# A change to a kernel

A Trainium2 kernel in raw Bass for eight cores. Each change is traced through the code before it is run; then its result is given, and at the end why.

## The inputs

From the reference program:

~~~python
D_MODEL = 1024
BATCH = 8
SEQ = 4096
DEPTH = 1
DA_HEADS = 4
DA_V_DIM = D_MODEL // (2 * DA_HEADS)
DA_HEAD_DIM = DA_V_DIM // 2
A_QK = DA_HEADS * 2 * DA_HEAD_DIM
A_V = DA_HEADS * DA_V_DIM
Q_BLOCK = 128
GLA_HEADS = 4
GLA_DV = D_MODEL // (2 * GLA_HEADS)
GLA_DK = GLA_DV // 2
B_QK = GLA_HEADS * GLA_DK
B_V = GLA_HEADS * GLA_DV
GLA_GATE_RANK = 16
GLA_TAU = 16.0
GLA_CHUNK = 64
RMS_EPS = 1e-6
SPLITS = (A_QK, A_QK, A_V, A_V,
          B_QK, B_QK, B_V, B_V, GLA_GATE_RANK,
          D_MODEL, D_MODEL)
D_IN = sum(SPLITS)
kernel_name = 'hybrid_diffattn_gla_gated_merge'
def setup_inputs(seed: int = 0) -> dict:
    key = jax.random.key(seed)
    ks = jax.random.split(key, 16)
    L = DEPTH
    nrm = jax.random.normal
    f32 = jnp.float32
    return {
        'x': nrm(ks[0], (BATCH, SEQ, D_MODEL), f32),
        'g_pre': 1.0 + 0.05 * nrm(ks[1], (L, D_MODEL), f32),
        'w_in': nrm(ks[2], (L, D_MODEL, D_IN), f32) * D_MODEL ** -0.5,
        'lam_q1': 0.1 * nrm(ks[3], (L, DA_HEAD_DIM), f32),
        'lam_k1': 0.1 * nrm(ks[4], (L, DA_HEAD_DIM), f32),
        'lam_q2': 0.1 * nrm(ks[5], (L, DA_HEAD_DIM), f32),
        'lam_k2': 0.1 * nrm(ks[6], (L, DA_HEAD_DIM), f32),
        'g_sub_a': 1.0 + 0.05 * nrm(ks[7], (L, DA_V_DIM), f32),
        'w_alpha': nrm(ks[8], (L, GLA_GATE_RANK, B_QK), f32) * GLA_GATE_RANK ** -0.5,
        'b_alpha': 0.1 * nrm(ks[9], (L, B_QK), f32),
        'g_sub_b': 1.0 + 0.05 * nrm(ks[10], (L, GLA_DV), f32),
        'w_up_a': nrm(ks[11], (L, A_V, D_MODEL), f32) * A_V ** -0.5,
        'w_up_b': nrm(ks[12], (L, B_V, D_MODEL), f32) * B_V ** -0.5,
        'w_out': nrm(ks[13], (L, D_MODEL, D_MODEL), f32) * D_MODEL ** -0.5,
        'g_post': 1.0 + 0.05 * nrm(ks[14], (L, D_MODEL), f32),
    }
~~~

## The kernel

This version passes the check below. Parts that the changes do not touch are left out, as marked.

~~~python
import math
from contextlib import ExitStack
import numpy as np
import ml_dtypes
import concourse.bass as bass
import concourse.mybir as mybir
from concourse.bass_utils import run_bass_kernel_spmd
F32 = mybir.dt.float32
BF16 = mybir.dt.bfloat16
AF = mybir.ActivationFunctionType
ALU = mybir.AluOpType
AX = mybir.AxisListType
S = 4096
D = 1024
T = 512
NT = S // T
DIN = 5648
EPS = 1e-6
LAM_INIT = 0.8 - 0.6 * math.exp(-0.3 * 0)
SLOPES = [2.0 ** (-8.0 * (h + 1) / 4) for h in range(4)]
C_QA, C_KA, C_VA, C_ZA, C_QB, C_VB, C_ZB, C_LR, C_GA, C_GB = 0, 512, 1024, 1536, 2048, 2560, 3072, 3584, 3600, 4624
W_QA, W_KA, W_VA, W_ZA, W_QK, W_VB, W_ZB, W_G, W_U, W_O = 0, 1, 2, 3, 4, 5, 6, 7, 11, 13
PLAIN_COL = {W_QA: C_QA, W_KA: C_KA, W_VA: C_VA, W_ZA: C_ZA, W_QK: C_QB, W_VB: C_VB, W_ZB: C_ZB}
NCHUNK = 15
EXP_SHIFT = 20.0
NORM_LIMIT = 134.0
ROUNDS = 12
TURN_X = lambda t: t >= 2
TURN_K = lambda t: t >= 1
TURN_B = lambda t: t >= 1
TURN_A = lambda t: 1 <= t < NT - 1
REACH = [int((104.0 + 2 * 137.0 / 8 + 127 * s) / (128 * s)) for s in SLOPES]
ENGS = ("pe", "act", "dve", "pool", "sp")
SEM_LAT = 0.15
DMA_US = {1 << 20: 3.25, 1 << 19: 1.8, 1 << 18: 1.05}
class _Buf:
    __slots__ = ("pool", "seq", "i", "users", "left", "before")
    def __init__(self, pool, seq):
        self.pool = pool
        self.seq = seq
        self.i = None
        self.users = []
        self.left = 0
        self.before = ()
class _Op:
    __slots__ = ("eng", "alts", "fn", "deps", "bufs", "is_dma", "sem", "val", "needs_inc", "prio", "idx", "mode", "atom", "table",
                 "stream", "pre", "nleft", "succ", "start", "fin", "ready", "nbytes", "due", "heirs")
class _Prog:
    def __init__(self, due=None):
        self.due = due
        self.ops = []
        self.last_writer = {}
        self.readers = {}
        self.stream = None
        self.work = {}
        self.early_key = None
        self.pools, self.fifo, self.made, self.given, self.base, self.limit = {}, {}, {}, {}, {}, {}
    def pool(self, name, n, fifo=True, early=0):
        self.pools[name] = [None] * (n + early)
        self.base[name] = n
        self.limit[name] = None
        self.fifo[name] = fifo
        self.made[name] = 0
        self.given[name] = 0
    def close(self, name):
        self.limit[name] = self.made[name]
    def at(self, *stream):
        self.stream = stream
    def buf(self, pool):
        self.made[pool] += 1
        return _Buf(pool, self.made[pool] - 1)
    def op(self, alts, fn, reads=(), writes=(), dma=None, nbytes=0, mode=None, atom=None, claim=(), after=(), table=None):
        o = _Op()
        o.alts, o.fn, o.eng = alts, fn, None
        o.is_dma, o.nbytes = dma is not None, nbytes
        o.sem, o.val, o.needs_inc = dma, 0, o.is_dma
        o.idx, o.mode, o.atom, o.table = len(self.ops), mode, atom, table
        o.stream = self.stream
        o.prio = self.work.get(o.stream, 0.0)
        if "pe" in alts:
            self.work[o.stream] = o.prio + alts["pe"][0]
        o.succ, o.start, o.fin, o.ready, o.heirs = [], 0.0, 0.0, 0.0, []
        o.due = None if self.due is None else self.due[o.idx]
        deps = {}
        for k in reads:
            w = self.last_writer.get(k)
            if w is not None:
                deps[w.idx] = (w, 0)
        for k in writes:
            for r in self.readers.get(k, ()):
                deps.setdefault(r.idx, (r, 1))
            w = self.last_writer.get(k)
            if w is not None and deps.get(w.idx, (w, 9))[1] != 0:
                deps[w.idx] = (w, 2)
        deps.pop(o.idx, None)
        o.deps = list(deps.values())
        pre = {}
        for k in after:
            for r in self.readers.get(k, ()):
                pre[r.idx] = r
            w = self.last_writer.get(k)
            if w is not None:
                pre[w.idx] = w
        o.pre = [r for i, r in pre.items() if i not in deps]
        o.bufs = []
        if self.early_key is not None and any(
                isinstance(b, _Buf) and b.pool in ("w", "xa", "hb") for b in [k[0] if isinstance(k, tuple) else k for k in list(reads) + list(writes)]):
            self.readers.setdefault("vxdone", []).append(o)
            self.readers.setdefault("xrdone", []).append(o)
            self.readers.setdefault("ytdone", []).append(o)
        for k in list(reads) + list(writes) + list(claim):
            b = k[0] if isinstance(k, tuple) else k
            if isinstance(b, _Buf) and b not in o.bufs:
                o.bufs.append(b)
                b.users.append(o)
                b.left += 1
        for k in reads:
            self.readers.setdefault(k, []).append(o)
        for k in writes:
            self.last_writer[k] = o
            self.readers[k] = []
        self.ops.append(o)
        return o
    def schedule(self):
        ops = self.ops
        free = dict.fromkeys(ENGS, 0.0)
        avail = {e: [] for e in ENGS}
        pools = self.pools
        dma_free = 0.0
        lock = None
        lock_left = 0
        pe_mode = table = None
        atoms = {}
        for o in ops:
            b, e = o.stream[:2]
            o.prio = b + (e - b) * o.prio / max(self.work.get(o.stream, 0.0), 0.01)
            o.nleft = len(o.deps) + len(o.pre)
            for d, _ in o.deps:
                d.succ.append(o)
            for d in o.pre:
                d.succ.append(o)
            if o.atom is not None:
                atoms[o.atom] = atoms.get(o.atom, 0) + 1
        for o in ops:
            if o.nleft == 0:
                for e in o.alts:
                    avail[e].append(o)
        order = []
        def place(pool):
            best, bt = None, 0.0
            late = self.limit[pool] is not None and self.given[pool] >= self.limit[pool]
            for i, b in enumerate(pools[pool][:self.base[pool]] if late else pools[pool]):
                if b is None:
                    return i, 0.0
                if b.left == 0:
                    t = max(u.fin for u in b.users) + SEM_LAT
                    if best is None or t < bt:
                        best, bt = i, t
            return best, bt
        while len(order) < len(ops):
            best = None
            placed = {}
            for e in ENGS:
                ef = free[e]
                for o in avail[e]:
                    if e == "pe" and lock is not None and o.atom != lock:
                        continue
                    st = o.ready if o.ready > ef else ef
                    if best is not None and st > best[0]:
                        continue
                    if len(o.alts) > 1 and any(max(o.ready, free[a]) + o.alts[a][0] < st + o.alts[e][0] for a in o.alts):
                        continue
                    ok = True
                    for b in o.bufs:
                        if b.i is None:
                            if self.fifo[b.pool] and b.seq != self.given[b.pool]:
                                ok = False
                                break
                            if b.pool not in placed:
                                placed[b.pool] = place(b.pool)
                            i, t = placed[b.pool]
                            if i is None:
                                ok = False
                                break
                            st = max(st, t)
                        else:
                            for u in b.before:
                                if u.fin + SEM_LAT > st:
                                    st = u.fin + SEM_LAT
                    if not ok:
                        continue
                    key = (st, o.prio if e == "pe" or o.due is None else o.due, o.idx)
                    if best is None or key < best[:3]:
                        best = (*key, o, e)
            if best is None: self.report(avail)
            assert best is not None, ("stuck", len(order), [(e, [x.idx for x in avail[e]][:5]) for e in ENGS])
            st, _, _, o, e = best
            for b in o.bufs:
                if b.i is None:
                    i, _t = place(b.pool)
                    old = pools[b.pool][i]
                    b.before = list(old.users) if old is not None else ()
                    b.i = i
                    pools[b.pool][i] = b
                    self.given[b.pool] += 1
                if b.before:
                    o.deps.extend((u, 1) for u in b.before)
                    for u in b.before:
                        u.heirs.append(o)
                b.left -= 1
            for a in o.alts:
                avail[a].remove(o)
            occ, tail = o.alts[e]
            if e == "pe" and o.mode != pe_mode:
                st += 0.1
                pe_mode = o.mode
            if e == "act" and o.table is not None and o.table != table:
                st += 1.29
                table = o.table
            o.eng, o.start = e, st
            free[e] = st + occ
            if o.is_dma:
                dma_free = max(dma_free, free[e]) + DMA_US.get(o.nbytes, o.nbytes / 290e3)
                o.fin = dma_free + 2.4
            else:
                o.fin = free[e] + tail
            if e == "pe" and o.atom is not None:
                if lock is None:
                    lock, lock_left = o.atom, atoms[o.atom]
                lock_left -= 1
                if lock_left == 0:
                    lock = None
            order.append(o)
            for s in o.succ:
                s.nleft -= 1
                if s.nleft == 0:
                    r = 0.0
                    for d, _ in s.deps:
                        if d.eng == "pe" and "pe" in s.alts:
                            t = d.start
                        elif "pe" in s.alts:
# ... lines 242 to 246 left out
                    for a in s.alts:
                        avail[a].append(s)
        self.ops = order
        self.span = max(o.fin for o in order)
    def needs(self):
        due = {}
        end = self.span
        for o in reversed(self.ops):
            d = end
            for s in o.succ + o.heirs:
                lag = 0.11 if "pe" in s.alts else SEM_LAT
                d = min(d, (s.start if s.eng == "pe" else due[s.idx]) - lag)
            occ, tail = o.alts[o.eng]
            due[o.idx] = d - (o.fin - o.start)
        return due
    def report(self, avail):
        for nm, bs in self.pools.items():
            print(nm, [(b.seq, b.left, b.users[0].idx) if b else None for b in bs], "given", self.given[nm])
        for e in ENGS:
            for x in avail[e][:5]:
                print(e, x.idx, [(b.pool, b.seq, b.i) for b in x.bufs])
    def bodies(self, sem_of):
        ops = self.ops
        def waits(o, d, kind):
            if d.is_dma or d.eng != o.eng:
                return True
            return o.eng in ("act", "dve", "pool")
        for o in ops:
            for d, kind in o.deps:
                if not d.is_dma and waits(o, d, kind):
                    d.needs_inc = True
        cnt = dict.fromkeys(ENGS, 0)
        dcnt = {}
        for o in ops:
            if o.is_dma:
                name = o.sem()
                dcnt[name] = dcnt.get(name, 0) + 16
# ... lines 284 to 290 left out
        for n, o in enumerate(ops):
            kn = known[o.eng]
            need = []
            for d in sorted((d for d, kind in o.deps if waits(o, d, kind)), key=lambda d: -at_issue[d.idx][0]):
                if kn.get(id(d.sem), 0) >= d.val:
                    continue
                need.append((d.sem, d.val))
                for k, v in at_issue[d.idx][1].items():
                    if kn.get(k, 0) < v:
# ... lines 300 to 303 left out
        def make(eng_name):
            my_ops = [o for o in ops if o.eng == eng_name]
            def body(e, finish=False):
                for o in my_ops[-1:] if finish else my_ops[:-1] if eng_name == "sp" else my_ops:
                    need = {}
                    for sem, v in waits_of[o.idx]:
                        need[id(sem)] = (sem, max(v, need.get(id(sem), (None, 0))[1]))
                    for sem, v in need.values():
                        e.wait_ge(sem, v)
                    ins = o.fn(e)
                    if o.needs_inc and ins is not None:
                        ins.then_inc(o.sem, 16 if o.is_dma else 1)
            return body
        return {eng_name: make(eng_name) for eng_name in ENGS}
def _pe(n):
    return {"pe": (max(n / 2400.0 + 0.0025, 0.025), 0.17)}
def _dve(n, rate=1.0, scalars=0):
    return (0.068 + 0.06 * scalars + n / rate / 960.0, 0.095)
def _act(n, psum=False):
    return ((0.051 if psum else 0.093) + n / 1200.0, 0.115)
def _pool(n):
    return (0.25 + n / 350.0, 0.05)
def _build(ntiles=NT):
    nc = bass.Bass("TRN2", target_bir_lowering=False, dynamic_dma_scratch_size=1024)
    def din(name, shape, dt=F32):
        return nc.dram_tensor(name, shape, dt, kind="ExternalInput").ap()
# ... lines 330 to 341 left out
    out = nc.dram_tensor("out", [S, D], F32, kind="ExternalOutput").ap()
    wsc = nc.dram_tensor("wsc", [NCHUNK, 128, 4096], BF16).ap()
    with ExitStack() as es:
        def SB(name, shape, dt):
            return es.enter_context(nc.sbuf_tensor("sb_" + name, shape, dt))
        def PSM(name, shape, dt):
            return es.enter_context(nc.psum_tensor("ps_" + name, shape, dt))
        KT = SB("KT", [128, 4, S], BF16)
        V = SB("V", [128, 4 * NT, 4, 130], BF16)
        NW = 3
        NWX = 2
# ... lines 353 to 356 left out
        xr = [SB(f"xr{i}", [128, 1024], F32) for i in range(2)]
        xa = [SB(f"xa{i}", [128, 1024], F32) for i in range(2)] + xr
        hT = [SB(f"hT{i}", [128, 8, T], BF16) for i in range(2)]
        QT = [SB(f"QT{i}", [128, 4, T], BF16) for i in range(2)]
# ... lines 361 to 365 left out
        yT = SB("yT", [128, 8, T], BF16)
        hb = [SB(f"hb{i}", [128, 1024], BF16) for i in range(2)] + [yT[:, 2 * i:2 * i + 2, :].rearrange("p a b -> p (a b)") for i in range(4)]
        NTMP = 5
        tmp = [SB(f"tmp{i}", [128, T], F32) for i in range(NTMP)]
        gl = SB("gl", [128, 2, T], F32)
        cum = SB("cum", [128, 2, T], F32)
        qtT = SB("qtT", [128, 2, 2, T], BF16)
        ktT = SB("ktT", [128, 2, T], BF16)
# ... lines 374 to 382 left out
        NPT = 4
        PT = [SB(f"PT{i}", [128, 2, T], BF16) for i in range(NPT)]
        NO = 4
        oaf = [SB(f"oaf{i}", [128, 128], F32) for i in range(NO)]
        otmp = [SB(f"otmp{i}", [128, 128], F32) for i in range(2)]
        junk = SB("junk", [128, 2, T], BF16)
        junkd = SB("junkd", [128, T], BF16)
        ident = SB("ident", [128, 128], BF16)
        tri4 = SB("tri4", [128, T], BF16)
# ... lines 392 to 400 left out
        NST = 4
        statA, statF, statB, statE = ([SB(f"stat{c}{i}", [128, 12], F32) for i in range(NST)] for c in "AFBE")
        lamv = tmp[0][:, 0:256]
        lamt = tmp[0][:, 256:384]
        wlr_st = tmp[1][:, 0:128].rearrange("p (kc c) -> p kc c", kc=8)
        walpha_st = tmp[1][:, 128:384]
        NSTG = 8
# ... lines 408 to 416 left out
        NPG = 2
        pg = [PSM(f"pg{i}", [128, 512], F32) for i in range(NPG)]
        def program(tag, near, due=None, dry=False):
            P = _Prog(due)
            for nm, n in (("pg", NPG), ("w", NW), ("xa", 2), ("xr", 2), ("hb", 2), ("tmp", NTMP), ("PT", NPT), ("oaf", NO), ("otmp", 2),
                          ("statA", NST), ("statF", NST), ("statB", NST), ("statE", NST), ("stg", NSTG), ("gatedB", 2)):
                P.pool(nm, n, nm not in ("pg", "tmp"), {"w": NWX, "xa": 2, "hb": 4}.get(nm, 0))
            sems = {}
            def sem_of(name):
                if name not in sems:
                    sems[name] = es.enter_context(nc.semaphore(f"s{tag}_{name}"))
                return sems[name]
            if not dry:
                for nm in ENGS:
                    sem_of(nm)
                for nm in ([f"cst{i}" for i in range(12)] + [f"stg{i}" for i in range(NSTG)] + [f"wld{i}" for i in range(NW + NWX)] + [f"wst{i}" for i in range(NW + NWX)]
                           + [f"xa{i}" for i in range(4)] + [f"xr{i}" for i in range(2)] + [f"sxr{i}" for i in range(2)] + [f"sxa{i}" for i in range(2)] + ["ko0", "ko1", "sy0", "sy1"]
                           + [f"th{i}" for i in range(6)] + ["tk0", "tk1", "tb0", "tb1"] + [f"ta{i}" for i in range(4)]):
                    sem_of(nm)
            def ptr(b):
                return pg[b.i][:, :].bitcast(BF16).rearrange("p (n c) -> p n c", c=128)
            def load(fn_out, src, sem, writes, nbytes, reads=()):
                return P.op({"sp": (0.38, 0.0)}, lambda e: e.dma_start(out=fn_out(), in_=src), reads=reads, writes=writes, dma=sem,
                            nbytes=nbytes)
# ... lines 441 to 448 left out
                def fn(e):
                    if e is nc.scalar:
                        return e.activation(out=out_f(), in_=in_f(), func=AF.Copy)
                    return e.tensor_copy(out=out_f(), in_=in_f())
                return P.op(alts, fn, reads=reads, writes=writes)
            def turn(out_f, in_f, reads, writes, sem, nbytes):
                return P.op({"sp": (0.6, 0.0)}, lambda e: e.dma_start_transpose(out=out_f(), in_=in_f()), reads=reads, writes=writes, dma=sem,
                            nbytes=2 * nbytes - 1)
            def mm(out_f, lhsT, rhs, start, stop, n, reads, writes, mode="full", atom=None, claim=(), after=(), **kw):
                lf = lhsT if callable(lhsT) else (lambda: lhsT)
                rf = rhs if callable(rhs) else (lambda: rhs)
                return P.op(_pe(n), lambda e: e.matmul(out=out_f(), lhsT=lf(), rhs=rf(), start=start, stop=stop, **kw),
                            reads=reads, writes=writes, mode=mode, atom=atom, claim=claim, after=after)
            def transpose(out_f, in_f, reads, writes, after=()):
                return P.op(_pe(128), lambda e: e.transpose(out=out_f(), in_=in_f(), identity=ident[:]), reads=list(reads) + ["ident"],
                            writes=writes, mode="full", after=after)
# ... lines 465 to 478 left out
            def small(eng, n, fn, reads, writes):
                return P.op({eng: _pool(n) if eng == "pool" else (_act(n) if eng == "act" else _dve(n))}, fn, reads=reads, writes=writes)
# ... lines 481 to 493 left out
            def v_ef(half):
                for par in range(2):
                    vv = V[:, half * 2 * NT:(half + 1) * 2 * NT, :, 128].rearrange("p (g two) h -> p g two h", two=2)[:, :, par, :]
                    small("dve", 64, lambda e, vv=vv, par=par: e.tensor_copy(out=vv, in_=eft[:, par * 4:par * 4 + 4].unsqueeze(1).to_broadcast([128, NT, 4])),
                          ["eft"], [f"Vef{half}{par}"] + (["vxdone"] if half else []))
# ... lines 499 to 520 left out
            def fill(t):
                P.at(t, t + 1, "fill")
            converted = set()
            WB = [-0.2] * 3 + [0.5] * 4 + [1.5] * 8
            def piece(w, k, c, src, rearr, scale, skey):
                b = P.buf("stg")
                P.op({"sp": (0.38, 0.0)}, lambda e: e.dma_start(out=stg[b.i] if rearr is None else stg[b.i].rearrange("p (a c) -> p a c", a=rearr), in_=src),
                     writes=[b], dma=lambda: f"stg{b.i}", nbytes=262144, claim=[w])
                def fn(e):
                    dst = wbuf[w.i][:, k * 512:(k + 1) * 512]
                    if e is nc.scalar:
                        return e.activation(out=dst, in_=stg[b.i], func=AF.Copy, scale=scale)
                    return e.tensor_scalar(out=dst, in0=stg[b.i], scalar1=scale, scalar2=None, op0=ALU.mult)
                P.op({"dve": _dve(512, 2.0, 1), "act": (0.6, 0.115), "pool": (1.7, 0.05)}, fn, reads=[b, "stgdone"] + skey, writes=[(w, k)])
            def acquire(c):
# ... lines 536 to 557 left out
                if c <= W_VA:
                    held.append((c, w))
                else:
                    store(c, w)
                return w
            held = []
            def store(c, w, gate=()):
                keep, P.stream = P.stream, (WB[c], WB[c] + 1)
                P.op({"sp": (0.38, 0.0)}, lambda e: e.dma_start(out=wsc[c], in_=wbuf[w.i][:, :]), reads=[(w, k) for k in range(8)] + list(gate),
                     writes=[f"wsc{c}"], dma=lambda: f"wst{w.i}", nbytes=1 << 20)
                P.stream = keep
            def group(b, n, reads, lhs, rhs, count=512, claim=(), after=(), out_f=None, last=(), mode="full"):
                for kc in range(n):
                    mm(out_f or (lambda: pg[b.i][:, :]), lambda kc=kc: lhs(kc), lambda kc=kc: rhs(kc), kc == 0, kc == n - 1, count,
                       reads if kc in (0, n - 1) else [], [b] + (list(last) if kc == n - 1 else []), mode=mode, claim=claim if kc == 0 else (),
                       after=after if kc == 0 else ())
            def wk(w):
                return [(w, k) for k in range(8)]
            def fm(w, t, col, b, claim=(), after=(), last=()):
                group(b, 8, wk(w) + [f"hT{t % 2}_{s}" for s in range(4)], lambda kc: wbuf[w.i][:, kc * 512 + col:kc * 512 + col + 128],
                      lambda kc: hT[t % 2][:, kc, :], claim=claim, after=after, last=last)
            def tm(w, t, s, b, claim=(), after=()):
                group(b, 8, wk(w) + [f"hT{t % 2}_{s}"], lambda kc: hT[t % 2][:, kc, s * 128:(s + 1) * 128],
                      lambda kc: wbuf[w.i][:, kc * 512:(kc + 1) * 512], claim=claim, after=after)
            def stage_a(t, gate=()):
                P.at(t - 0.6, t - 0.15, "a") if t > 1 else P.at((-2, -0.5)[t], (-1, -0.3)[t], "a")
                for s in range(4):
                    g = 4 * t + s
                    xb, h, st = P.buf("xa"), P.buf("hb"), P.buf("statA")
                    load(lambda xb=xb: xa[xb.i][:], x[g * 128:(g + 1) * 128, :], lambda xb=xb: f"xa{xb.i}", [xb], 524288,
                         reads=[f"gates{t - 2}"] if t >= 2 else list(gate))
                    P.op({"act": (1.04, 0.02)}, lambda e, xb=xb, h=h, st=st: e.activation(out=hb[h.i][:, :], in_=xa[xb.i][:], func=AF.Square,
                                                                                               accum_out=statA[st.i][:, 0:1]),
                         reads=[xb], writes=[h, st])
                    P.op({"dve": _dve(1)}, lambda e, st=st: e.tensor_scalar(out=statA[st.i][:, 1:2], in0=statA[st.i][:, 0:1], scalar1=1.0 / D, scalar2=EPS,
                                                                           op0=ALU.mult, op1=ALU.add), reads=[st], writes=[(st, 1)])
                    P.op({"pool": (0.45, 0.1)}, lambda e, st=st: e.tensor_tensor(out=statA[st.i][:, 2:3], in0=statA[st.i][:, 1:2], in1=mhalf[:, 0:1], op=ALU.pow),
                         reads=[(st, 1), "mhalf"], writes=[(st, 2)])
                    P.op({"dve": _dve(1024, 2.0, 1)}, lambda e, xb=xb, h=h, st=st: e.tensor_scalar(out=hb[h.i][:, :], in0=xa[xb.i][:], scalar1=statA[st.i][:, 2:3],
                                                                                           scalar2=None, op0=ALU.mult),
                         reads=[xb, (st, 2)], writes=[h])
                    if TURN_X(t):
                        turn(lambda s=s: hT[t % 2][:, :, s * 128:(s + 1) * 128], lambda h=h: hb[h.i][:, :], [h], [f"hT{t % 2}_{s}"],
                             lambda h=h: f"th{h.i}", 262144)
                        continue
                    b = P.buf("pg")
                    for kc in range(8):
                        transpose(lambda kc=kc, b=b: ptr(b)[:, kc, :], lambda kc=kc, h=h: hb[h.i][:, kc * 128:(kc + 1) * 128], [h], [b],
                                  after=[f"hT{t % 2}_{s}"])
                    copy(lambda t=t, s=s: hT[t % 2][:, :, s * 128:(s + 1) * 128], lambda b=b: ptr(b), [b], [f"hT{t % 2}_{s}"], 1024, bf_in=True)
            def silu(w, t, s, dst, key):
                b, z = P.buf("pg"), P.buf("tmp")
                tm(w, t, s, b, claim=[z], after=[f"{key}{s}"])
                P.op({"act": _act(512, True)}, lambda e: e.activation(out=tmp[z.i][:], in_=pg[b.i][:], func=AF.Tanh, scale=0.5), table="tanh", reads=[b], writes=[z])
                P.op({"dve": _dve(512)}, lambda e: e.scalar_tensor_tensor(out=dst[:, s, :], in0=tmp[z.i][:], scalar=1.0, in1=pg[b.i][:], op0=ALU.add,
                                                                         op1=ALU.mult), reads=[b, z], writes=[f"{key}{s}"])
            def b_qa(w, t):
                for j in range(4):
                    b = P.buf("pg")
                    fm(w, t, j * 128, b, after=[f"QT{t % 2}_{j}"])
                    copy(lambda j=j: QT[t % 2][:, j, :], lambda b=b: pg[b.i][:], [b], [f"QT{t % 2}_{j}"], 512)
            def b_ka(w, t):
                for j in range(4):
                    b = P.buf("pg")
                    fm(w, t, j * 128, b)
                    copy(lambda j=j: KT[:, j, t * T:(t + 1) * T], lambda b=b: pg[b.i][:], [b], [f"KT{j}_{t}"] + (["stgdone"] if t == 4 else []), 512)
            def b_va(w, t):
                if t == 4:
                    v_ef(1)
                for s in range(4):
                    b = P.buf("pg")
                    tm(w, t, s, b)
                    v_out(4 * t + s, lambda b=b: pg[b.i][:], b)
            def v_out(g, src, key):
                P.op({"dve": _dve(512)}, lambda e: e.tensor_tensor(
                    out=V[:, g, :, 0:128], in0=src().rearrange("p (h c) -> p h c", h=4),
                    in1=eft[:, (g % 2) * 4:(g % 2) * 4 + 4].unsqueeze(2).to_broadcast([128, 4, 128]), op=ALU.mult),
                    reads=[key, "eft", f"Vef{g // (2 * NT)}{g % 2}"], writes=[f"V{g}"])
# ... lines 636 to 666 left out
            def opening(ws):
                for i, c in enumerate((W_QA, W_KA, W_VA)):
                    w = acquire(c)
                    ws.append(w)
                    if i == 1:
                        pgs = [P.buf("pg") for _ in range(2)]
# ... lines 673 to 694 left out
            def stage_batt(t, ws):
                for i, (c, f) in enumerate(((W_QA, b_qa), (W_KA, b_ka), (W_VA, b_va))):
                    if i == len(ws):
                        ws.append(acquire(c))
                    f(ws[i], t)
                if near:
                    keep = P.stream
                    norms(t)
                    if t == ntiles - 1:
                        decide(t)
                    P.stream = keep
            def stage_za(t):
                w = acquire(W_ZA)
                for s in range(4):
                    silu(w, t, s, szA, "szA")
            def stage_glaproj(t):
# ... lines 711 to 733 left out
                for c in range(2):
                    P.op({"dve": (1.12, 0.095)}, lambda e, c=c: e.tensor_tensor_scan(out=cum[:, c, :], data0=rmask[:, :], data1=gl[:, c, :], initial=0.0,
                                                                               op0=ALU.mult, op1=ALU.add), reads=[f"gl{c}", "rmask"], writes=[f"cum{c}"])
                P.op({"act": _act(1024)}, lambda e: e.activation(out=gl[:, :, :], in_=cum[:, :, :], func=AF.Exp, scale=-1.0 / 16.0),
                     reads=["cum0", "cum1"], writes=["gl0", "gl1"])
                P.op({"act": _act(1024)}, lambda e: e.activation(out=cum[:, :, :], in_=cum[:, :, :], func=AF.Exp, scale=1.0 / 16.0),
                     reads=["cum0", "cum1"], writes=["cum0", "cum1"])
                P.op({"dve": _dve(8)}, lambda e: e.tensor_copy(out=eblast[:], in_=gl[:, :, :].rearrange("p c (s j) -> p c s j", j=128)[:, :, :, 127]),
# ... lines 742 to 752 left out
                for c in range(2):
                    b = P.buf("pg")
                    fm(w, t, 256 + c * 128, b, after=[f"ktT{c}", f"cum{c}"])
                    P.op({"dve": _dve(512)}, lambda e, c=c, b=b: e.tensor_tensor(out=ktT[:, c, :], in0=pg[b.i][:], in1=cum[:, c, :], op=ALU.mult),
                         reads=[b, f"cum{c}"], writes=[f"ktT{c}"])
                P.at(*{ntiles - 1: (t + 0.3, t + 0.35), 1: (t + 0.2, t + 0.25)}.get(t, (t + 0.7, t + 0.75)), "k")
                if TURN_K(t):
# ... lines 760 to 762 left out
                for s in range(0 if TURN_K(t) else 4):
                    for c in range(2):
                        transpose(lambda s=s, c=c, b=b: ptr(b)[:, s * 2 + c, :], lambda s=s, c=c: ktT[:, c, s * 128:(s + 1) * 128],
                                  ["ktT0", "ktT1"], [b], after=["khat0", "khat1"])
                if not TURN_K(t):
                    copy(lambda: khat[:].rearrange("p s c k -> p (s c) k"), lambda b=b: ptr(b), [b], ["khat0", "khat1"], 1024, bf_in=True)
                fill(t)
                w = acquire(W_ZB)
                for s in range(4):
                    silu(w, t, s, szB, "szB")
            def gb_home(t):
                if t == ntiles - 1 and ntiles > 1:
                    return QT[(t + 1) % 2], "gbL", [f"QT{(t + 1) % 2}_{h}" for h in range(4)]
                return gbT, "gbT", []
            def stage_gla(t):
                gbh, gbk, gbw = gb_home(t)
                P.at(*{ntiles - 1: (t + 0.35, t + 0.8), 0: (t + 0.75, t + 1.2)}.get(t, (t + 0.75, t + 1)), "c")
                for s in range(4):
                    sl = slice(s * 128, (s + 1) * 128)
                    bA = P.buf("pg")
                    for c in range(2):
                        mm(lambda c=c, bA=bA: pg[bA.i][:, c * 256:(c + 1) * 256], ktT[:, c, sl], qtT[:, c, :, sl], True, True, 256,
                           [f"ktT{c}", f"qtT{c}"], [bA], after=["ATs"])
                    P.op({"dve": _dve(512)}, lambda e, bA=bA: e.tensor_tensor(out=ATs[:], in0=pg[bA.i][:], in1=tri4[:], op=ALU.mult), reads=[bA, "tri4"],
                         writes=["ATs"])
                    bS = P.buf("pg")
                    for c in range(2):
                        mm(lambda c=c, bS=bS: pg[bS.i][:, c * 256:(c + 1) * 256], khat[:, s, c, :], vb[:, s, c * 256:(c + 1) * 256], True, True, 256,
                           [f"khat{c}", f"vb{s}"], [bS], after=["ste0", "ste1"])
                    bO = P.buf("pg")
                    for hd in range(4):
                        c, hh = hd // 2, hd % 2
                        mm(lambda hd=hd, bO=bO: pg[bO.i][:, hd * 128:(hd + 1) * 128], qtT[:, c, hh, sl], stbf[:, c, :], True, False, 128,
                           ["qtT0", "qtT1", "stbf", "ATs"], [bO], after=[f"cum{s % 2}"])
                        mm(lambda hd=hd, bO=bO: pg[bO.i][:, hd * 128:(hd + 1) * 128], ATs[:, hd * 128:(hd + 1) * 128], vb[:, s, hd * 128:(hd + 1) * 128],
                           False, True, 128, ["ATs", f"vb{s}"], [bO])
                    for hh in range(2):
                        p0 = 64 * hh
                        P.op({"dve": _dve(256)}, lambda e, hh=hh, p0=p0, bS=bS: e.tensor_tensor(
                            out=ste[p0:p0 + 64, :, :], in0=pg[bS.i][p0:p0 + 64, :].rearrange("p (c hv v) -> p c hv v", c=2, hv=2)[:, :, hh, :],
                            in1=state[p0:p0 + 64, :, :], op=ALU.add), reads=[bS, "state"], writes=[f"ste{hh}"])
                    P.op({"dve": _dve(256)}, lambda e, s=s: e.tensor_tensor(out=state[:], in0=ste[:], in1=eblast[:, :, s:s + 1].to_broadcast([128, 2, 128]),
                                                                           op=ALU.mult), reads=["ste0", "ste1", "eblast"], writes=["state"])
                    copy(lambda: stbf[:], lambda: state[:], ["state"], ["stbf"], 256, psum=False, engs=("act", "pool"))
                    oi = s % 2
                    copy(lambda oi=oi: cum[:, oi, :], lambda bO=bO: pg[bO.i][:], [bO], [f"cum{oi}"], 512)
                    st = P.buf("statB")
                    for hd in range(4):
                        P.op({"dve": _dve(128)}, lambda e, hd=hd, oi=oi, st=st: e.scalar_tensor_tensor(
                            out=junkd[:, hd * 128:(hd + 1) * 128], in0=cum[:, oi, hd * 128:(hd + 1) * 128], scalar=1.0 / 128, in1=cum[:, oi, hd * 128:(hd + 1) * 128],
                            op0=ALU.mult, op1=ALU.mult, accum_out=statB[st.i][:, hd:hd + 1]), reads=[f"cum{oi}"], writes=[(st, hd)])
                    P.op({"dve": _dve(4)}, lambda e, st=st: e.tensor_scalar(out=statB[st.i][:, 4:8], in0=statB[st.i][:, 0:4], scalar1=EPS, scalar2=None,
                                                                           op0=ALU.add), reads=[(st, hd) for hd in range(4)], writes=[(st, 4)])
                    P.op({"pool": (0.95, 0.1)}, lambda e, st=st: e.tensor_tensor(out=statB[st.i][:, 8:12], in0=statB[st.i][:, 4:8], in1=mhalf[:, 0:4],
                                                                                op=ALU.pow), reads=[(st, 4), "mhalf"], writes=[(st, 8)])
                    gb = P.buf("gatedB")
                    for hd in range(4):
                        P.op({"dve": _dve(128, 1.0, 1)}, lambda e, hd=hd, oi=oi, st=st, gb=gb, s=s: e.scalar_tensor_tensor(
                            out=gatedB[gb.i][:, hd * 128:(hd + 1) * 128], in0=cum[:, oi, hd * 128:(hd + 1) * 128], scalar=statB[st.i][:, 8 + hd:9 + hd],
                            in1=szB[:, s, hd * 128:(hd + 1) * 128], op0=ALU.mult, op1=ALU.mult),
                            reads=[f"cum{oi}", (st, 8), f"szB{s}"], writes=[(gb, hd)])
                    if TURN_B(t):
                        turn(lambda sl=sl: gbh[:, :, sl], lambda gb=gb: gatedB[gb.i][:, :], [gb] + [(gb, x) for x in range(4)], [f"{gbk}{s}"] + gbw,
                             lambda gb=gb: f"tb{gb.i}", 131072)
                        continue
                    b = P.buf("pg")
                    for hd in range(4):
                        transpose(lambda hd=hd, b=b: ptr(b)[:, hd, :], lambda hd=hd, gb=gb: gatedB[gb.i][:, hd * 128:(hd + 1) * 128],
                                  [(gb, x) for x in range(4)], [b], after=[f"{gbk}{s}"])
                    copy(lambda sl=sl: gbh[:, :, sl], lambda b=b: ptr(b)[:, 0:4, :], [b], [f"{gbk}{s}"] + gbw, 512, bf_in=True)
            def stage_att(t):
                P.at(t, t + 1, "att")
                units = [(h, u) for u in range(2) for h in range(4)]
                def live(h, u, i, kbi, a):
                    d = 2 * (2 * t + u - i) + a - kbi
                    return d >= 0 and (not near or d <= REACH[h])
                def pieces(h, u, i):
                    got, off = [], 0
                    for kbi in sorted(range(2), key=lambda k: (-sum(live(h, u, i, k, a) for a in range(2)), k)):
                        av = [a for a in range(2) if live(h, u, i, kbi, a)]
                        if av:
                            got.append((kbi, av, off))
                            off += 128 * len(av)
                    return got, off
                pairs = [(h, u, i) for h, u in units for i in range(2 * t + u + 1) if pieces(h, u, i)[0]]
                pts = {}
                begun = set()
                def qk_pair(p, half, atom, other=None):
                    h, u, i = p
                    U = 2 * t + u
                    q0 = u * 256
                    diag = i == U
                    pt = P.buf("PT")
                    pts[p] = pt
                    got, width = pieces(h, u, i)
                    for x, (kbi, av, off) in enumerate(got):
                        kb = 2 * i + kbi
                        n = 128 * len(av)
                        for m in range(2):
                            lead = half == 0 and x == 0 and m == 0 and other is not None
                            P.op({"pe": (0.004 if m == 0 else n / 2400.0 + 0.0025, 0.17)},
                                 lambda e, kb=kb, m=m, off=off, c=q0 + 128 * av[0], n=n: e.matmul(
# ... lines 865 to 873 left out
                        def tri(e):
                            v = PT[pt.i][:].rearrange("p m (b c) -> p m b c", c=128)[:, :, 0:4:2, :]
                            return e.affine_select(out=v, in_=v, pattern=[[0, 2], [0, 2], [1, 128]], compare_op=ALU.is_ge, fill=0.0, base=0,
                                                   channel_multiplier=-1)
                        P.op({"pool": (0.7, 0.05)}, tri, reads=[pt], writes=[pt])
                def pv_pair(p):
                    h, u, i = p
                    U = 2 * t + u
                    pt = pts[p]
                    got = sorted(pieces(h, u, i)[0])
                    for a in range(2):
                        for kbi, av, off in got:
                            if a not in av:
                                continue
                            kb = 2 * i + kbi
                            for m in range(2):
                                first = (h, u, a) not in begun
                                begun.add((h, u, a))
                                mm(lambda a=a, m=m: acc[a][:, m * 130:m * 130 + 129],
# ... lines 893 to 896 left out
                def evac(h, u, a):
# ... lines 898 to 907 left out
                    P.op({"dve": _dve(128)}, lambda e: e.scalar_tensor_tensor(
                        out=otmp[o1.i][:], in0=oaf[o2.i][:], scalar=1.0 / 128, in1=oaf[o2.i][:], op0=ALU.mult, op1=ALU.mult, accum_out=statE[st.i][:, 2:3]),
                        reads=[o2], writes=[(st, 2), o1])
                    P.op({"dve": _dve(1)}, lambda e: e.tensor_scalar(out=statE[st.i][:, 3:4], in0=statE[st.i][:, 2:3], scalar1=EPS, scalar2=None, op0=ALU.add),
# ... lines 912 to 918 left out
                for b in range(len(duos) + 1):
                    if b < len(duos):
                        for i, p in enumerate(duos[b]):
                            qk_pair(p, i, (t, b), duos[b][1] if i == 0 and len(duos[b]) == 2 else None)
                    if b >= 1:
                        for p in duos[b - 1]:
                            pv_pair(p)
            def tanh_home(t, j, ab):
                if t < ntiles - 1 or ntiles == 1 or j > 3:
                    z = P.buf("tmp")
                    return lambda: tmp[z.i][:], [z], [z]
                if j < 2:
                    if ab == 0:
                        ends[j] = P.buf("xa")
                    z = ends[j]
                    return lambda: xa[z.i][:, ab * 512:(ab + 1) * 512], [(z, ab)], [z]
                q = 2 * (j - 2) + ab
                v = hT[(t + 1) % 2][:, 2 * q:2 * q + 2, :].rearrange("p a b -> p (a b)").bitcast(F32)
                return lambda: v, [f"hX{q}"] + [f"hT{(t + 1) % 2}_{i}" for i in range(4)], []
            ends = {}
            tanhs = {}
            def gates(t, j, wg):
                for ab in range(2):
                    b = P.buf("pg")
                    ap, keys, claim = tanh_home(t, j, ab)
                    col = ab * 256 + (j % 2) * 128
                    fm(wg, t, col, b, claim=claim, last=[f"gates{t}"] if j == 7 and ab == 1 else [])
                    P.op({"act": _act(512, True)}, lambda e, b=b, ap=ap: e.activation(out=ap(), in_=pg[b.i][:], func=AF.Tanh, scale=0.5), table="tanh",
                         reads=[b], writes=keys)
                    tanhs[t, j, ab] = ap, keys[:1]
            def ups(t, j, wu):
                gbh, gbk, _ = gb_home(t)
                if j == 0:
                    for a in range(4):
                        if TURN_A(t):
                            turn(lambda a=a: gaT[:, :, a * 128:(a + 1) * 128], lambda a=a: gatedA[:, a, :], [f"gA{a}_{x}" for x in range(4)], [f"gaT{a}"],
                                 lambda a=a: f"ta{a}", 131072)
                            continue
                        if t == ntiles - 1 and a >= 2:
                            b, src = f"qk{a - 2}", lambda a=a: qk[:, 2 * (a - 2), :].bitcast(BF16).rearrange("p (n c) -> p n c", c=128)
                        else:
                            b = P.buf("pg")
                            src = lambda b=b: ptr(b)
                        for hd in range(4):
                            transpose(lambda hd=hd, src=src: src()[:, hd, :], lambda a=a, hd=hd: gatedA[:, a, hd * 128:(hd + 1) * 128],
                                      [f"gA{a}_{x}" for x in range(4)], [b], after=[f"gaT{a}"])
                        copy(lambda a=a: gaT[:, :, a * 128:(a + 1) * 128], lambda src=src: src()[:, 0:4, :], [b], [f"gaT{a}"], 512, bf_in=True)
                zs = [tanhs.pop((t, j, ab)) for ab in range(2)]
                for ab, (src, name) in enumerate(((gaT, "gaT"), (gbh, gbk))):
                    b = P.buf("pg") if t < ntiles - 1 or ntiles == 1 else f"acc{ab}"
                    home = (lambda b=b: pg[b.i][:]) if isinstance(b, _Buf) else (lambda ab=ab: acc[ab][:, :])
                    off = ab * 2048 + (j % 4) * 128
                    ap, keys = zs[ab]
# ... lines 972 to 975 left out
                P.op({"dve": _dve(512)}, lambda e, j=j, p=zs[0][0], q=zs[1][0]: e.tensor_tensor(out=yT[:, j, :], in0=p(), in1=q(), op=ALU.add),
                     reads=zs[0][1] + zs[1][1], writes=[f"yT{j}"] + (["ytdone"] if t == 0 and j == 0 else []))
            def stage_e(t, ahead=0):
                fill(t + 1)
                seq = []
                if ahead:
                    for j in range(8):
                        seq.append(("u", j))
                        if j in (0, 2, 4, 5):
                            seq.append(("g", ahead + (0, 2, 4, 5).index(j)))
                else:
                    for j in range(8):
# ... lines 988 to 998 left out
            def end_f(t, wo):
                rows = []
                for s in range(4):
                    g = 4 * t + s
                    kind = "xa" if s >= 2 else "xr"
                    xb, st = P.buf(kind), P.buf("statF")
                    xt = lambda xb=xb, kind=kind: (xa if kind == "xa" else xr)[xb.i]
                    load(lambda xt=xt: xt()[:], x[g * 128:(g + 1) * 128, :], lambda xb=xb, kind=kind: f"{kind}{xb.i}", [xb], 524288)
                    if s < 2:
# ... lines 1008 to 1010 left out
                    else:
                        bs = [P.buf("pg") for _ in range(2)]
                        homes = [(lambda b=b: pg[b.i][:, :], b) for b in bs]
                    rows.append((g, xb, st, xt, kind, homes))
                def part(s, kcs):
                    for hh in range(2):
                        out_f, key = rows[s][5][hh]
                        for kc in kcs:
                            mm(out_f, lambda kc=kc, s=s: yT[:, kc, :][:, s * 128:(s + 1) * 128],
                               lambda kc=kc, hh=hh: wo[kc // 4][0][:, (kc % 4) * 1024 + hh * 512:(kc % 4) * 1024 + (hh + 1) * 512], kc == 0, kc == 7, 512,
                               [f"yT{kc}"] + ([f"wo{kc // 4}"] if kc % 4 == 0 else []), [key])
                def close(s):
                    g, xb, st, xt, kind, homes = rows[s]
                    zs = []
                    for hh in range(2):
                        src, key = homes[hh]
                        z = P.buf("tmp")
                        zs.append(z)
                        P.op({"act": (0.571, 0.2)}, lambda e, src=src, st=st, hh=hh: e.activation(out=junk[:, hh, :], in_=src(), func=AF.Square, scale=1.0 / 32.0,
                                                                                              accum_out=statF[st.i][:, hh:hh + 1]),
                             reads=[key], writes=[(st, hh), f"junk{hh}"])
                        P.op({"dve": _dve(512)}, lambda e, src=src, z=z, hh=hh: e.tensor_tensor(out=tmp[z.i][:], in0=src(), in1=gpost[:, hh * 512:(hh + 1) * 512],
# ... lines 1033 to 1057 left out
            def stage_f(t):
                last = t == ntiles - 1 and ntiles == NT
                if last:
                    wo = []
                    for i in range(2):
                        P.op({"sp": (0.38, 0.0)}, lambda e, i=i: e.dma_start(out=KT[:, i, :], in_=wsc[W_O + i]), reads=[f"wsc{W_O + i}"],
                             writes=[f"KT{i}_{k}" for k in range(NT)] + [f"wo{i}"], dma=lambda i=i: f"ko{i}", nbytes=1 << 20)
                        wo.append((KT[:, i, :], [f"wo{i}"] * 8))
                else:
                    wo = [(lambda w=w: wbuf[w.i], [(w, k) for k in range(8)]) for w in (acquire(W_O), acquire(W_O + 1))]
# ... lines 1068 to 1070 left out
                for s in range(4):
                    g = 4 * t + s
                    kind = "xa" if last and s >= 2 else "xr"
                    xb, st = P.buf(kind), P.buf("statF")
                    xt = lambda xb=xb, kind=kind: (xa if kind == "xa" else xr)[xb.i]
                    load(lambda xt=xt: xt()[:], x[g * 128:(g + 1) * 128, :], lambda xb=xb, kind=kind: f"{kind}{xb.i}", [xb] + (["xrdone"] if g == 0 else []),
                         524288, reads=[] if last else ["yT0"])
                    zs = []
                    for hh in range(2):
                        b, z = P.buf("pg"), P.buf("tmp")
                        zs.append(z)
                        group(b, 8, [f"yT{kc}" for kc in range(8)] + [wo[i][1][2 * k + hh] for i in range(2) for k in range(4)],
                              lambda kc, s=s: yT[:, kc, s * 128:(s + 1) * 128],
                              lambda kc, hh=hh: (wo[kc // 4][0]() if callable(wo[kc // 4][0]) else wo[kc // 4][0])[
                                  :, (kc % 4) * 1024 + hh * 512:(kc % 4) * 1024 + (hh + 1) * 512], claim=[z])
                        P.op({"act": (0.571, 0.02)}, lambda e, b=b, st=st, hh=hh: e.activation(out=junk[:, hh, :], in_=pg[b.i][:], func=AF.Square,
                                                                                                     accum_out=statF[st.i][:, hh:hh + 1]),
                             reads=[b], writes=[(st, hh), f"junk{hh}"])
                        P.op({"dve": _dve(512)}, lambda e, b=b, z=z, hh=hh: e.tensor_tensor(out=tmp[z.i][:], in0=pg[b.i][:], in1=gpost[:, hh * 512:(hh + 1) * 512],
# ... lines 1090 to 1162 left out
        gate = es.enter_context(nc.semaphore("s_gate"))
# ... lines 1164 to 1184 left out
def _host_consts():
# ... lines 1186 to 1195 left out
    return {
        "ident": np.eye(128, dtype=np.float32).astype(bf),
        "tri4": np.tile(tri, (1, 4)).astype(bf),
# ... lines 1199 to 1201 left out
_CACHE = {}
# ... lines 1203 to 1229 left out
~~~

## The check

Each version is built for the chip and then run in the instruction-level simulator with its race detector on. The run must end, and the outputs must be finite and agree with the reference within bounds. A version can fail by a data race, a semaphore race, a deadlock, NaN or inf, wrong values, a read of memory that it has not written, or a refusal by the build. The simulator fills memory that was never written with NaN and refuses most reads of bytes that still belong to an earlier tile. The race detector takes semaphore waits and drains, with what follows from them, as order. Queue order serves between TensorE's matmuls and transposes, except in the row-tile case below; on another engine it does not order a compute instruction's write after an earlier compute instruction's read, whatever the distance. It also counts as data races, when nothing orders them, two engines on one PSUM bank and 32-partition quadrant, reads included; two matmuls from different row tiles of one tiling mode into one bank and quadrant; and two Pool instructions in which different Q7 cores both read or both write the same 16 partitions, the cores being counted from each operand's start partition. A wait on an engine's compute instruction covers its earlier compute instructions. Most reads of SBUF or PSUM bytes last written under another tensor's name are refused, padding included.

## Change 1, to the kernel above

~~~diff
--- before.py
+++ after.py
@@ -24,6 +24,8 @@
 NCHUNK = 15
 EXP_SHIFT = 20.0
 NORM_LIMIT = 134.0
+BACKLOG = 3.0
+EARLY = {"w": "vxdone", "xa": "xrdone", "hb": "ytdone"}
 ROUNDS = 12
 TURN_X = lambda t: t >= 2
 TURN_K = lambda t: t >= 1
@@ -103,11 +105,10 @@
                 pre[w.idx] = w
         o.pre = [r for i, r in pre.items() if i not in deps]
         o.bufs = []
-        if self.early_key is not None and any(
-                isinstance(b, _Buf) and b.pool in ("w", "xa", "hb") for b in [k[0] if isinstance(k, tuple) else k for k in list(reads) + list(writes)]):
-            self.readers.setdefault("vxdone", []).append(o)
-            self.readers.setdefault("xrdone", []).append(o)
-            self.readers.setdefault("ytdone", []).append(o)
+        if self.early_key is not None:
+            for p in {b.pool for b in [k[0] if isinstance(k, tuple) else k for k in list(reads) + list(writes)] if isinstance(b, _Buf)}:
+                if p in EARLY:
+                    self.readers.setdefault(EARLY[p], []).append(o)
         for k in list(reads) + list(writes) + list(claim):
             b = k[0] if isinstance(k, tuple) else k
             if isinstance(b, _Buf) and b not in o.bufs:
@@ -166,6 +167,8 @@
                     if e == "pe" and lock is not None and o.atom != lock:
                         continue
                     st = o.ready if o.ready > ef else ef
+                    if o.is_dma and st < dma_free - BACKLOG:
+                        st = dma_free - BACKLOG
                     if best is not None and st > best[0]:
                         continue
                     if len(o.alts) > 1 and any(max(o.ready, free[a]) + o.alts[a][0] < st + o.alts[e][0] for a in o.alts):
@@ -810,7 +813,7 @@
                     for hd in range(4):
                         P.op({"dve": _dve(128)}, lambda e, hd=hd, oi=oi, st=st: e.scalar_tensor_tensor(
                             out=junkd[:, hd * 128:(hd + 1) * 128], in0=cum[:, oi, hd * 128:(hd + 1) * 128], scalar=1.0 / 128, in1=cum[:, oi, hd * 128:(hd + 1) * 128],
-                            op0=ALU.mult, op1=ALU.mult, accum_out=statB[st.i][:, hd:hd + 1]), reads=[f"cum{oi}"], writes=[(st, hd)])
+                            op0=ALU.mult, op1=ALU.mult, accum_out=statB[st.i][:, hd:hd + 1]), reads=[f"cum{oi}"], writes=[(st, hd), f"junkd{hd}"])
                     P.op({"dve": _dve(4)}, lambda e, st=st: e.tensor_scalar(out=statB[st.i][:, 4:8], in0=statB[st.i][:, 0:4], scalar1=EPS, scalar2=None,
                                                                            op0=ALU.add), reads=[(st, hd) for hd in range(4)], writes=[(st, 4)])
                     P.op({"pool": (0.95, 0.1)}, lambda e, st=st: e.tensor_tensor(out=statB[st.i][:, 8:12], in0=statB[st.i][:, 4:8], in1=mhalf[:, 0:4],
~~~

### Trace

1. Hunks in order.
 - (a) Two module constants are added: `BACKLOG = 3.0`, and `EARLY`, which maps pools `w`, `xa`, `hb` to keys `vxdone`, `xrdone`, `ytdone`.
 - (b) In `op`, an operation touching one of the three pools used to become a reader of all three keys. It now reads only the key of the pool it touches.
 - (c) In `schedule`, a DMA's modelled start is raised to at least `dma_free - BACKLOG`.
 - (d) The four GLA square-sum operations on DVE also write the key `junkd{hd}`.
 - Shapes, addresses, semaphore names and slot counts do not change.

2. Hunk (b), registration. A key is either a `_Buf`, a tuple whose first member may be a `_Buf`, or a string. The comprehension filters with `isinstance(..., _Buf)` before `b.pool` is evaluated, so strings such as `"stgdone"` or `"hT0_1"` are dropped. The Square activation of `stage_a` reads `xb` and writes `h` and `st`. Its pool set is {xa, hb, statA}, so it registers under `xrdone` and `ytdone`. A transpose reading `[h]` registers under `ytdone`, and a matmul reading `(w, 0)` registers under `vxdone`. `claim` was not examined before and is not examined now; a claimed buffer's bytes are not touched by the claiming operation.

3. Does any alias lose its guard? First `xa`: `xa = [...2] + xr`, so slots 2 and 3 are `xr[0]` and `xr[1]`. The first foreign write is the `stage_f(0)` load, which writes `xrdone` at g = 0. Its waits cover every registered toucher of an `xa` buffer: the load DMA, the ACT Square and the DVE scale. Only `xa` operations can touch those bytes under the early name. The g = 1 load into the other xr slot does not write `xrdone`. However, `"xr"` is a fifo pool, so sequence 1 gets its slot after sequence 0, and both go to SP. SP has then already executed the waits of g = 0, and a wait that SP has met precedes everything SP issues later. The guard holds for both slots.

4. `hb`: slots 2 to 5 are `yT[:, 0:2]`, `[:, 2:4]`, `[:, 4:6]` and `[:, 6:8]`, all of yT. The key `ytdone` is written by the DVE add for t = 0, j = 0, which therefore waits for the Square (ACT), the scale (DVE) and the PE transposes on hb. The j = 1 to 7 adds carry only `yT{j}`. Could one of them be placed before j = 0? The printed code adds no edge forbidding it. The diff removes prerequisites from j = 0 (all w and xa operations) and none from j = 1, so j = 0 becomes ready no later relative to its siblings by this hunk. With j = 0 first on DVE, its waits also precede the others. This is a residual dependence on the schedule, and hunk (b) makes it smaller.

5. `w`: with `NW = 3` and `NWX = 2`, two 4096-element bf16 chunks are early slots. Their home is in the left-out lines 353 to 356. The key is written only by `v_ef` for half 1, called at t = 4, which points to the second half of V: 16 x 4 x 130 = 8320 elements per partition against 2 x 4096 = 8192, so they fit. They cannot share yT (4096 elements, fully covered by hb) or xr without a conflict already while the early names are in use, since edges to a later release would not separate these pools from one another. The par = 0 operation waits for all w readers; par = 1 meets par = 0 as last writer of `vxdone`, and a DVE to DVE dependency is waited for in `bodies`. `v_out` for g = 16 reads `Vef10` and for g = 17 `Vef11`, so every later V write follows.

6. Are all w touches registered? `group` puts reads on kc = 0 and kc = n - 1 only. Matmuls complete in program order by the Trainium skill's TensorE page, and a wait on kc = n - 1 covers the earlier ones. Piece conversions write `(w, k)`, and `store` reads all eight `(w, k)`, so its DMA is registered and is waited for to its full count. Whether `early_key` is cleared and `close` called at the right points is in left-out lines; the diff does not move them.

7. Could an operation have relied on a removed cross edge for different bytes? The staging buffers use their own key `stgdone`, written by the `b_ka` copies at t = 4, and conversions still read it. xr versus w, yT versus xa and V versus hb have no shared bytes in the printed declarations. DMA semaphores are one per slot: `xa2` and `xr0` are different semaphores over the same memory, ordered by step 3. A second load on `xa{i}` waits through `b.before` for users that include the first load, so counts of two DMAs do not mix.

8. Hunk (c). `dma_free` is a local initialised to 0.0 before the loop, so the name is bound. At the first trip, `st < 0.0 - 3.0` is false. In the middle, with dma_free = 40 and st = 30, st becomes 37. The value is finite, so a candidate stays a candidate, and SP's `free` advances to 37.38. Can this starve the builder? `best` is None only if no operation can get a slot, which time does not decide. Greedy slot order can change, though, and a "stuck" assertion depends on order. `stg`, `xa`, `hb` and `w` are fifo, and (b) only removes prerequisites, so a new holding cycle is unlikely, though `pg` and `tmp` are not fifo and the printed code does not exclude one.

9. Can the new order deadlock the machine? Each operation enters `order` after all its `deps`, `pre` and `b.before` users, because a slot is reusable only when `left == 0`. Every engine's queue follows that one order, so no cyclic wait forms. Added start times never enter the emitted waits.

10. Does reordering expose missing edges? Slot reuse is edged by `b.before` for every user, PSUM `pg` included. The `atom` lock holds the row-tiled PE groups together irrespective of DMA times. The setup aliases `lamv` on tmp[0] and `wlr_st` on tmp[1] have their keys in left-out lines, so nothing can be stated about them.

11. Hunk (d). At s = 0, `junkd0` to `junkd3` get writers; at s = 1, each operation depends on its predecessor (kind 2). Both are DVE, `waits` returns True, and `needs_inc` is set before the counts are assigned. Predecessors have smaller indices, so there is no cycle. The column ranges hd * 128 match the keys. This adds order on a scratch whose result is not read here; the arithmetic is untouched.

12. Index stability: `due[o.idx]` needs the same operation count in each round. No `P.op` call is added, so indices agree.

13. Weighing. No certain fault is found. The riskiest new access is the `stage_f(0)` load into `xr[0]`, which no longer waits for w and hb users. It is closed by `EARLY["xa"] = "xrdone"`, together with `[xb] + (["xrdone"] if g == 0 else [])`. What remains is a latent missing edge uncovered by a changed schedule, first as a data race. The forecast is a pass.

Verdict before the run: it passes the check (chance of passing: 80 in 100).

### Result

The version passed the check. It also gave the right result on a Trainium2 chip.

## Why change 1 passed

A near version failed with a data race:

~~~text
RaceCondition: Single-core race (core 0)
WRITE(sb_junkd) without proper synchronization with prior op WRITE(sb_junkd) which is DVE instruction #511, but this WRITE is only synchronized with DVE instructions through #510.
[cut]
~~~

From that version to this one:

~~~diff
--- before.py
+++ after.py
@@ -814,5 +814,5 @@
                         P.op({"dve": _dve(128)}, lambda e, hd=hd, oi=oi, st=st: e.scalar_tensor_tensor(
                             out=junkd[:, hd * 128:(hd + 1) * 128], in0=cum[:, oi, hd * 128:(hd + 1) * 128], scalar=1.0 / 128, in1=cum[:, oi, hd * 128:(hd + 1) * 128],
-                            op0=ALU.mult, op1=ALU.mult, accum_out=statB[st.i][:, hd:hd + 1]), reads=[f"cum{oi}"], writes=[(st, hd)])
+                            op0=ALU.mult, op1=ALU.mult, accum_out=statB[st.i][:, hd:hd + 1]), reads=[f"cum{oi}"], writes=[(st, hd), f"junkd{hd}"])
                     P.op({"dve": _dve(4)}, lambda e, st=st: e.tensor_scalar(out=statB[st.i][:, 4:8], in0=statB[st.i][:, 0:4], scalar1=EPS, scalar2=None,
                                                                            op0=ALU.add), reads=[(st, hd) for hd in range(4)], writes=[(st, 4)])
~~~

The easiest place to break was the scratch `junkd`. The four square sums of each `s` write `junkd[:, hd * 128:(hd + 1) * 128]`, and the next `s` writes the same columns. Nothing printed reads that scratch. Without a key, `op` sees no dependency between the two writes. `cum{oi}` and the `statB` buffers alternate or rotate, so they do not tie one `s` to the next.

The near version lacks only `f"junkd{hd}"` in `writes`. Its message names WRITE against WRITE on `sb_junkd`: the prior write is DVE #511, the wait reaches only #510. The pair is likely the same `hd` in two neighbouring values of `s`. The check's rule decides it: the detector counts waits and drains as order, and among compute instructions queue order serves only TensorE's.

With the key, the later write takes the earlier as a dependency of kind 2. `return o.eng in ("act", "dve", "pool")` makes it a real wait.

The kernel before the change also lacked the key. Likely the schedule protected it: the `statB` `tensor_scalar` reads all four `(st, hd)`, and if it stood between the two writes, its wait covered the first. The `EARLY` and `BACKLOG` hunks can move operations; which one did so is not run. The early-slot keys still cover their own pools.

The trace in hindsight. The forecast was right. Step 11 reads the deciding line correctly but calls it merely added order on a scratch; step 10 asks about missing edges and omits `junkd`, the one the near run shows.
False: step 13, "no longer waits for w and hb users". The Square and the scale touch `xa` and `hb`, so they stay under `xrdone`, as step 2 says. Step 4, "all w and xa operations": the same two stay under `ytdone`. Step 8, "`best` is None only if no operation can get a slot": the `lock` test also skips PE operations outside the open atom, whatever slots are free.
Steps 5, 6 and 10 lean on left-out lines. The pass settles that this schedule builds, ends and shows no race; the j = 1 to 7 order remains open for other schedules.

To carry over. When a change to a list scheduler's timing or prerequisites can reorder operations, check every write-only scratch on DVE for a dependency key between successive writes, since an intervening wait may have been its only order.
